# Stick-breaking attention rebuilt around sigmoids, a reversed multiplicative scan and PE transposes, with the head loop software-pipelined and the branch gate moved to one sigmoid

A Trainium2 kernel in Tile, reviewed for correctness before it was run.

## The reference

~~~python
import jax
import jax.numpy as jnp
from jax import lax
import numpy as np
D_MODEL = 1024
BATCH = 1
SEQ = 512
DEPTH = 1
SB_HEADS = 16
SB_HEAD_DIM = 64
SB_WIDTH = SB_HEADS * SB_HEAD_DIM
RET_HEADS = 4
RET_QK_DIM = 256
RET_V_DIM = 2 * RET_QK_DIM
RET_QK_WIDTH = RET_HEADS * RET_QK_DIM
RET_V_WIDTH = RET_HEADS * RET_V_DIM
N_BRANCH = 2
BLOCK = 128
D_FF = -(-8 * D_MODEL // (3 * 256)) * 256
ROPE_BASE = 10000.0
EPS = 1e-6
N_MOD = 6
IN_SPLITS = (SB_WIDTH, 2 * SB_WIDTH, 3 * SB_WIDTH,
             3 * SB_WIDTH + RET_QK_WIDTH,
             3 * SB_WIDTH + 2 * RET_QK_WIDTH,
             3 * SB_WIDTH + 2 * RET_QK_WIDTH + RET_V_WIDTH,
             3 * SB_WIDTH + 2 * RET_QK_WIDTH + 2 * RET_V_WIDTH)
IN_WIDTH = 3 * SB_WIDTH + 2 * RET_QK_WIDTH + 2 * RET_V_WIDTH + N_BRANCH * D_MODEL
kernel_name = 'hybrid_stickbreaking_retention_block'
def rmsnorm(t, g):
    tf = t.astype(jnp.float32)
    y = tf * lax.rsqrt(jnp.mean(tf * tf, axis=-1, keepdims=True) + EPS)
    return (y * g.astype(jnp.float32)).astype(t.dtype)
def head_rmsnorm(t):
    tf = t.astype(jnp.float32)
    return (tf * lax.rsqrt(jnp.mean(tf * tf, axis=-1, keepdims=True) + EPS)).astype(t.dtype)
def modulate(h, shift, scale):
    return h * (1.0 + scale[:, None, :]) + shift[:, None, :]
def rotary(t):
    s, d = t.shape[1], t.shape[-1]
    inv_freq = ROPE_BASE ** (-jnp.arange(0, d, 2, dtype=jnp.float32) / d)
    ang = jnp.arange(s, dtype=jnp.float32)[:, None] * inv_freq[None, :]
    cos = jnp.cos(ang)[None, :, None, :]
    sin = jnp.sin(ang)[None, :, None, :]
    t1, t2 = jnp.split(t.astype(jnp.float32), 2, axis=-1)
    return jnp.concatenate([t1 * cos - t2 * sin, t1 * sin + t2 * cos], axis=-1).astype(t.dtype)
def stick_breaking_attention(q, k, v):
    s_len = q.shape[2]
    scale = SB_HEAD_DIM ** -0.5
    outs = []
    for i in range(s_len // BLOCK):
        end = (i + 1) * BLOCK
        qb = q[:, :, i * BLOCK:end]
        kb = k[:, :, :end]
        vb = v[:, :, :end]
        z = jnp.einsum('bhtd,bhsd->bhts', qb, kb).astype(jnp.float32) * scale
        t_pos = i * BLOCK + jnp.arange(BLOCK)
        s_pos = jnp.arange(end)
        mask = s_pos[None, :] < t_pos[:, None]
        log_1m_beta = jnp.where(mask, jax.nn.log_sigmoid(-z), 0.0)
        after = lax.cumsum(log_1m_beta, axis=3, reverse=True) - log_1m_beta
        log_a = jax.nn.log_sigmoid(z) + after
        a = jnp.where(mask, jnp.exp(log_a), 0.0)
        outs.append(jnp.einsum('bhts,bhsd->bhtd', a.astype(v.dtype), vb))
    return jnp.concatenate(outs, axis=2)
def retention(q, k, v):
    out_dtype = v.dtype
    q = q.astype(jnp.float32)
    k = k.astype(jnp.float32)
    v = v.astype(jnp.float32)
    b, h, s_len, dk = q.shape
    dv = v.shape[-1]
    n_chunks = s_len // BLOCK
    log_gamma = jnp.log(1.0 - 2.0 ** (-5.0 - jnp.arange(h, dtype=jnp.float32)))
    idx = jnp.arange(BLOCK, dtype=jnp.float32)
    diff = idx[:, None] - idx[None, :]
    decay_mask = jnp.where(diff >= 0, jnp.exp(jnp.maximum(diff, 0.0) * log_gamma[:, None, None]), 0.0)
    query_decay = jnp.exp((idx + 1.0) * log_gamma[:, None])
    key_decay = jnp.exp((BLOCK - 1.0 - idx) * log_gamma[:, None])
    chunk_decay = jnp.exp(BLOCK * log_gamma)
    qc = q.reshape(b, h, n_chunks, BLOCK, dk)
    kc = k.reshape(b, h, n_chunks, BLOCK, dk)
    vc = v.reshape(b, h, n_chunks, BLOCK, dv)
    scores = jnp.einsum('bhncd,bhnmd->bhncm', qc, kc) * decay_mask[None, :, None]
    intra = jnp.einsum('bhncm,bhnme->bhnce', scores, vc)
    k_dec = kc * key_decay[None, :, None, :, None]
    def step(state, xs):
        q_i, k_i, v_i = xs
        cross = jnp.einsum('bhcd,bhde->bhce', q_i, state) * query_decay[None, :, :, None]
        state = state * chunk_decay[None, :, None, None] + jnp.einsum('bhcd,bhce->bhde', k_i, v_i)
        return state, cross
    xs = (jnp.moveaxis(qc, 2, 0), jnp.moveaxis(k_dec, 2, 0), jnp.moveaxis(vc, 2, 0))
    init = jnp.zeros((b, h, dk, dv), jnp.float32)
    _, cross = lax.scan(step, init, xs)
    out = intra + jnp.moveaxis(cross, 0, 2)
    return out.reshape(b, h, s_len, dv).astype(out_dtype)
def setup_inputs(seed: int = 0) -> dict:
    key = jax.random.key(seed)
    ks = jax.random.split(key, 14)
    def nrm(k, shape, fan_in):
        return jax.random.normal(k, shape, jnp.float32) * (fan_in ** -0.5)
    x = jax.random.normal(ks[0], (BATCH, SEQ, D_MODEL), jnp.float32)
    c = jax.random.normal(ks[1], (BATCH, D_MODEL), jnp.float32)
    w_ada = nrm(ks[2], (DEPTH, D_MODEL, N_MOD * D_MODEL), D_MODEL)
    b_ada = 0.02 * jax.random.normal(ks[3], (DEPTH, N_MOD * D_MODEL), jnp.float32)
    g_norm1 = 1.0 + 0.02 * jax.random.normal(ks[4], (DEPTH, D_MODEL), jnp.float32)
    w_in = nrm(ks[5], (DEPTH, D_MODEL, IN_WIDTH), D_MODEL)
    b_branch = 0.02 * jax.random.normal(ks[6], (DEPTH, N_BRANCH * D_MODEL), jnp.float32)
    w_proj_sb = nrm(ks[7], (DEPTH, SB_WIDTH, D_MODEL), SB_WIDTH)
    w_proj_ret = nrm(ks[8], (DEPTH, RET_V_WIDTH, D_MODEL), RET_V_WIDTH)
    w_out = nrm(ks[9], (DEPTH, D_MODEL, D_MODEL), D_MODEL)
    g_norm2 = 1.0 + 0.02 * jax.random.normal(ks[10], (DEPTH, D_MODEL), jnp.float32)
    w_ffn_in = nrm(ks[11], (DEPTH, D_MODEL, 2 * D_FF), D_MODEL)
    w_ffn_out = nrm(ks[12], (DEPTH, D_FF, D_MODEL), D_FF)
    g_final = 1.0 + 0.02 * jax.random.normal(ks[13], (D_MODEL,), jnp.float32)
    return {'x': x, 'c': c, 'w_ada': w_ada, 'b_ada': b_ada, 'g_norm1': g_norm1,
            'w_in': w_in, 'b_branch': b_branch, 'w_proj_sb': w_proj_sb,
            'w_proj_ret': w_proj_ret, 'w_out': w_out, 'g_norm2': g_norm2,
            'w_ffn_in': w_ffn_in, 'w_ffn_out': w_ffn_out, 'g_final': g_final}
def reference(x, c, w_ada, b_ada, g_norm1, w_in, b_branch, w_proj_sb, w_proj_ret,
              w_out, g_norm2, w_ffn_in, w_ffn_out, g_final):
    b, s_len, _ = x.shape
    c_act = jax.nn.silu(c)
    for l in range(DEPTH):
        mod = jnp.einsum('bd,de->be', c_act, w_ada[l]) + b_ada[l]
        shift1, scale1, gate1, shift2, scale2, gate2 = jnp.split(mod, N_MOD, axis=-1)
        hmix = modulate(rmsnorm(x, g_norm1[l]), shift1, scale1)
        proj = jnp.einsum('bsd,de->bse', hmix, w_in[l])
        sb_q, sb_k, sb_v, r_q, r_k, r_v, r_g, br = jnp.split(proj, IN_SPLITS, axis=-1)
        def sb_heads(t):
            return t.reshape(b, s_len, SB_HEADS, SB_HEAD_DIM).transpose(0, 2, 1, 3)
        o_sb = stick_breaking_attention(sb_heads(sb_q), sb_heads(sb_k), sb_heads(sb_v))
        o_sb = o_sb.transpose(0, 2, 1, 3).reshape(b, s_len, SB_WIDTH)
        rq = rotary(r_q.reshape(b, s_len, RET_HEADS, RET_QK_DIM))
        rk = rotary(r_k.reshape(b, s_len, RET_HEADS, RET_QK_DIM)) * (RET_QK_DIM ** -0.5)
        rv = r_v.reshape(b, s_len, RET_HEADS, RET_V_DIM)
        o_ret = retention(rq.transpose(0, 2, 1, 3), rk.transpose(0, 2, 1, 3), rv.transpose(0, 2, 1, 3))
        o_ret = head_rmsnorm(o_ret.transpose(0, 2, 1, 3)).reshape(b, s_len, RET_V_WIDTH)
        o_ret = jax.nn.silu(r_g) * o_ret
        g_sb, g_ret = jnp.split(jax.nn.sigmoid(br + b_branch[l]), N_BRANCH, axis=-1)
        merged = (g_sb * jnp.einsum('bse,ed->bsd', o_sb, w_proj_sb[l])
                  + g_ret * jnp.einsum('bse,ed->bsd', o_ret, w_proj_ret[l]))
        x = x + gate1[:, None, :] * jnp.einsum('bsd,de->bse', merged, w_out[l])
        hffn = modulate(rmsnorm(x, g_norm2[l]), shift2, scale2)
        a, u = jnp.split(jnp.einsum('bsd,df->bsf', hffn, w_ffn_in[l]), 2, axis=-1)
        x = x + gate2[:, None, :] * jnp.einsum('bsf,fd->bsd', jax.nn.silu(a) * u, w_ffn_out[l])
    return rmsnorm(x, g_final)
_drawn_inputs = setup_inputs
def setup_inputs(seed=0):
    import zlib
    import numpy as np
    out = dict(_drawn_inputs(seed))
    spreads = {}
    factors = {'g_norm1': 4.474, 'b_branch': 8.0, 'g_norm2': 4.448, 'g_final': 2.784}
    for name, (base, spread) in spreads.items():
        noise = np.random.default_rng([zlib.crc32(name.encode()), seed]).standard_normal(out[name].shape)
        drawn = base * np.exp(spread * noise) if base else spread * noise
        out[name] = jnp.asarray(drawn.astype(out[name].dtype))
    for name, factor in factors.items():
        out[name] = (out[name] * factor).astype(out[name].dtype)
    return out
~~~

## The kernel before

This version passed the check below.

Parts that the change does not touch are left out, as marked.

~~~python
from contextlib import ExitStack
import numpy as np
import concourse.bacc as _bacc
import concourse.bass as bass
import concourse.tile as tile
from concourse import mybir
from concourse._compat import with_exitstack
from concourse.bass_utils import run_bass_kernel_spmd
F32 = mybir.dt.float32
F32R = mybir.dt.float32r
I32 = mybir.dt.int32
AF = mybir.ActivationFunctionType
ALU = mybir.AluOpType
PSUM = bass.MemoryType.PSUM
DRAM = bass.MemoryType.DRAM
P = 128
D = 1024
S = 512
KT = D // P
SBH = 16
HD = 64
RH = 4
RK = 256
RV = 512
DFF = 2816
NF = DFF // P
EPS = 1e-6
WCOLS = 1024
C_Q, C_K, C_V = 0, 1024, 2048
C_RQ, C_RK, C_RV, C_RG, C_BR = 3072, 4096, 5120, 7168, 9216
PE_SHIFT = (0,)
FF_CHUNKS = ((0, 1), (1, 2), (3, 2), (5, 2), (7, 2), (9, 2))
def weight_plan():
# ... lines 34 to 36 left out
    def rng(a, n):
        return [(a, n)]
    for kt in range(KT):
        add(("start", kt), "w_in", kt * P, 1, [(C_RQ, 256), (C_RK, 256), (C_RV, 256)])
    groups = [(("vg", h), (C_RV + h * RV, C_RG + h * RV)) for h in range(1, RH)] + [("sv", (C_V, C_V + 512))]
    for name, cols in groups:
# ... lines 43 to 67 left out
    for p in range(NF // 2):
        for half, c in ((0, 0), (0, 1), (1, 1), (1, 0)):
            add(("ff", p, half, c), "w_ffn_in", half * 512, 4, rng(c * DFF + p * 256, 256))
    for c, (p0, n) in enumerate(FF_CHUNKS):
        for i in range(4):
            add(("fo", c, i), "w_ffn_out", p0 * 256, 2 * n, rng(i * 256, 256))
    return plan
BUFS = dict(raw=3, araw=2, whi=4, wlo=4, h=8, q=8, v=4, s=8, qp=2, o=8, t=7, ps=4, z=3, av=1, sm=12)
PLAN = weight_plan()
WIDX = {e[0]: n for n, e in enumerate(PLAN)}
ADA = (
    [(j, 8 + j) for j in range(8)]
    + [(16 + 2 * i, 17 + 2 * i) for i in range(4)]
    + [(24 + j, 32 + j) for j in range(8)]
    + [(40 + 2 * i, 41 + 2 * i) for i in range(4)]
)
SM_BADA, SM_G1, SM_G2, SM_GF, SM_BB, SM_C, SM_N = 0, 48, 56, 64, 72, 88, 96
GEO = ((0, 0, 0, 512), (1, 0, 128, 384), (2, 0, 256, 256), (2, 256, 256, 256))
BANKW = (512, 384, 512)
@with_exitstack
def kernel_body(
    ctx: ExitStack,
    tc: tile.TileContext,
    xT: bass.AP,
    wp: bass.AP,
    wada: bass.AP,
    smalls: bass.AP,
    consts: bass.AP,
    out: bass.AP,
):
    nc = tc.nc
    cpool = ctx.enter_context(tc.tile_pool(name="cpool", bufs=1))
    wpool = ctx.enter_context(tc.tile_pool(name="wpool", bufs=1))
    apool = ctx.enter_context(tc.tile_pool(name="apool", bufs=1))
    pspool = ctx.enter_context(tc.tile_pool(name="pspool", bufs=8, space=PSUM))
    dpool = ctx.enter_context(tc.tile_pool(name="dpool", bufs=1, space=DRAM))
    uid = [0]
    def nm(s):
        uid[0] += 1
        return f"{s}_{uid[0]}"
    def ps():
        return pspool.tile([P, S], F32, tag="ps", bufs=BUFS["ps"], name=nm("ps"))
    def psa():
        return pspool.tile([P, S], F32, tag="av", bufs=BUFS["av"], name=nm("av"))
    def psz():
        return pspool.tile([P, S], F32, tag="z", bufs=BUFS["z"], name=nm("z"))
    def pair(tag):
        return apool.tile([P, 2, S], F32R, tag=tag, bufs=BUFS[tag], name=nm(tag))
    def tmp():
        return apool.tile([P, S], F32, tag="t", bufs=BUFS["t"], name=nm("t"))
    def otile():
        return apool.tile([P, S], F32, tag="o", bufs=BUFS["o"], name=nm("o"))
    def small(n, dt=F32):
        return cpool.tile([P, n], dt, tag=f"sm{n}{dt}", bufs=BUFS["sm"], name=nm("sm"))
    def f(ap):
        return ap.bitcast(F32)
    NCON = 2 * P + 48
    con = cpool.tile([P, NCON], F32, name="con")
    def table(src):
        t = wpool.tile([P, WCOLS], F32, tag="wlo", bufs=BUFS["wlo"], name=nm("table"))
        nc.sync.dma_start(t[:, : src.shape[1]], src)
        return t
    sm = cpool.tile([P, SM_N], F32, name="sm")
    cact = wpool.tile([P, D], F32, tag="whi", bufs=BUFS["whi"], name="cact")
    nc.sync.dma_start(sm, smalls)
    xts = []
    for j in range(KT):
        xt = otile()
        nc.sync.dma_start(xt, xT[j * P : (j + 1) * P, :])
        xts.append(xt)
    ident = con[:, 0:P]
    gk = con[:, 2 * P : 2 * P + 16]
    gq = con[:, 2 * P + 16 : 2 * P + 32]
    gq2 = con[:, 2 * P + 32 : 2 * P + 48]
    nc.sync.dma_start(con[:, P:], consts[:, P:NCON])
    ones = cpool.tile([P, P], F32, name="ones")
    nc.vector.memset(ones, 1.0)
    eps = cpool.tile([P, 1], F32, name="eps")
    nc.vector.memset(eps, EPS)
    nc.gpsimd.affine_select(ident, ones, pattern=[[1, P]], compare_op=ALU.is_equal, fill=0.0, base=0,
                            channel_multiplier=-1)
    mod = cpool.tile([P, 48], F32, name="mod")
    ccol, g1b = mod[:, 0:KT], mod[:, KT : 2 * KT]
    negtri = cpool.tile([P, P], F32R, name="negtri")
    negones = cpool.tile([P, P], F32R, name="negones")
    nc.vector.tensor_scalar_mul(negones, ones, -1.0)
    def load_raw(src, n, tag="raw"):
        raw = wpool.tile([P, WCOLS], F32, tag=tag, bufs=BUFS[tag], name=nm(tag))
        nc.sync.dma_start(raw[:, :n], src[:, :n])
        return raw
    def split(dst_hi, dst_lo, src, scale=1.0, eng=None):
        nc.scalar.activation(dst_hi, src, AF.Copy, scale=scale)
        if isinstance(scale, float) and scale == 1.0:
            return (eng or nc.vector).tensor_sub(dst_lo, src, f(dst_hi))
        return nc.vector.scalar_tensor_tensor(
            dst_lo, src, scale, f(dst_hi), op0=ALU.mult, op1=ALU.subtract
        )
    last_low = [None]
    def weight(key, eng=None):
# ... lines 167 to 171 left out
        hi = wpool.tile([P, WCOLS], F32R, tag="whi", bufs=BUFS["whi"], name=nm("whi"))
        lo = wpool.tile([P, WCOLS], F32R, tag="wlo", bufs=BUFS["wlo"], name=nm("wlo"))
        last_low[0] = split(hi[:, :n], lo[:, :n], raw[:, :n], eng=eng)
        v = lambda t: t[:, :n].rearrange("p (k c) -> p k c", k=nk)
        return v(hi), v(lo)
    def mm(o, lhs, rhs, start, stop):
        return nc.tensor.matmul(o, lhs, rhs, start=start, stop=stop, skip_group_check=True).ins
    def mm3(o, lh, ll, rh, rl, start, stop):
        mm(o, lh, rh, start, False)
        mm(o, lh, rl, False, False)
        mm(o, ll, rh, False, stop)
    def gemm(o, w, acts, start=True, stop=True, t0=0, t1=S, ks=None):
        hi, lo = w
        n = len(acts)
        for k in ks or range(n):
            a = acts[k]
            ah, al = a if isinstance(a, tuple) else (a[:, 0, :], a[:, 1, :])
            mm3(o, hi[:, k, :], lo[:, k, :], ah[:, t0:t1], al[:, t0:t1],
                start and k == 0, stop and k == n - 1)
    def ada(n):
        pair_cols = []
        for half, c in enumerate(ADA[n]):
            if n < KT:
                raw = apool.tile([P, D], F32, tag="s", bufs=BUFS["s"], name=nm("sraw"))
# ... lines 196 to 204 left out
        return pair_cols
    def gain(scale, g):
        a = small(1)
        nc.vector.scalar_tensor_tensor(a, scale, 1.0, g, op0=ALU.add, op1=ALU.mult)
        return a
    def sumsq(x, acc, eng=None):
        sq = tmp()[:, : x.shape[-1]]
        nc.scalar.activation(sq, x, AF.Square)
        if acc is None:
# ... lines 214 to 216 left out
    def colsum(o, sq, first=True, last=True):
        for b in range(4):
            mm(o[:, b : b + 1], sq[:, b * P : (b + 1) * P], ones[:, 0:1],
               first and b == 0, last and b == 3)
    def rsqrt(v):
        y, t, w = (small(4)[:, : v.shape[-1]] for _ in range(3))
        nc.vector.tensor_scalar(
            y.bitcast(I32), v.bitcast(I32), 1, None, op0=ALU.logical_shift_right
        )
        nc.vector.tensor_scalar(
            y.bitcast(I32), y.bitcast(I32), -1, 0x5F1FFFF9, op0=ALU.mult, op1=ALU.add
        )
        k = 0.703952253
        nc.vector.tensor_mul(t, y, y)
        nc.vector.tensor_mul(t, t, v)
        nc.vector.scalar_tensor_tensor(y, t, 2.38924456, y, op0=ALU.subtract, op1=ALU.mult)
        nc.vector.tensor_mul(t, y, y)
        nc.vector.scalar_tensor_tensor(w, t, k * k, v, op0=ALU.mult, op1=ALU.mult)
        nc.vector.tensor_scalar(t, w, 0.375, -1.25, op0=ALU.mult, op1=ALU.add)
        nc.vector.tensor_mul(t, t, w)
        nc.vector.scalar_tensor_tensor(y, t, 1.875, y, op0=ALU.add, op1=ALU.mult)
        return y, -k
    def rsqrt_act(v):
        y, t, w = (small(4)[:, : v.shape[-1]] for _ in range(3))
        nc.scalar.activation(w, v, AF.Ln)
        nc.scalar.activation(y, w, AF.Exp, scale=-0.5)
        nc.vector.scalar_tensor_tensor(t, y, -0.5, y, op0=ALU.mult, op1=ALU.mult)
        nc.vector.tensor_mul(t, t, v)
        nc.vector.scalar_tensor_tensor(y, t, 1.5, y, op0=ALU.add, op1=ALU.mult)
        return y, 1.0
    HALVES = (slice(0, 256), slice(256, 512))
    def rsqrt_rows(o, out):
        both = tmp()
        y, t = both[:, 0:256], both[:, 256:512]
        nc.scalar.activation(t, o, AF.Ln, scale=1.0 / D, bias=eps)
        nc.scalar.activation(y, t, AF.Exp, scale=-0.5)
        nc.vector.scalar_tensor_tensor(t, y, -0.5 / D, y, op0=ALU.mult, op1=ALU.mult)
        nc.vector.scalar_tensor_tensor(t, o, D * EPS, t, op0=ALU.add, op1=ALU.mult)
        nc.vector.scalar_tensor_tensor(out, t, 1.5, y, op0=ALU.add, op1=ALU.mult)
    def ln_exp_tables():
        return tc.keep_in_program_order(
            nc.scalar.preload_act_table_set("natural_log_exp_and_others")
        )
    last_diag = [None]
    def bcast(yc, o=None):
        y, cst = yc
        o = o or psz()
        for b in range(4):
            dg = cpool.tile([P, P], F32, tag="diag", bufs=3, name=nm("diag"))
            last_diag[0] = nc.vector.tensor_scalar(
                dg, ident, y[:, b : b + 1], cst, op0=ALU.mult, op1=ALU.mult
            )
            mm(o[:, b * P : (b + 1) * P], ones, dg, b == 0, b == 3)
        return o
    def rms(o, n):
        v = small(4)
        nc.vector.tensor_scalar(v, o[:, 0:4], 1.0 / n, EPS, op0=ALU.mult, op1=ALU.add)
        return rsqrt_act(v)
    def modulated(x, r, a, sh):
        xn = tmp()
        nc.vector.tensor_mul(xn, x, r)
        nc.scalar.activation(xn, xn, AF.Identity, bias=sh, scale=a)
        h = pair("h")
        split(h[:, 0, :], h[:, 1, :], xn)
        return h
    def ada_load(n):
        res = {}
        for half in (1, 0) if n == 0 else (0, 1):
            raw = apool.tile([P, D], F32, tag="s", bufs=BUFS["s"], name=nm("sraw"))
# ... lines 286 to 288 left out
    def start_weight(kt):
        raw = load_raw(wp[WIDX[("start", kt)]], 768)
        hi = wpool.tile([P, WCOLS], F32R, tag="whi", bufs=BUFS["whi"], name=nm("whi"))
        lo = wpool.tile([P, WCOLS], F32R, tag="wlo", bufs=BUFS["wlo"], name=nm("wlo"))
        return raw[:, :768], hi[:, :768], lo[:, :768]
    raws, wts = {}, {}
    for kt in range(2):
        raws[kt] = ada_load(kt)
        wts[kt] = start_weight(kt)
    cols_, mods, ts, hs = {}, {}, {}, []
    def dot(n, half):
        col = small(1)
        raw = raws[n][half]
        nc.vector.scalar_tensor_tensor(
            raw, raw, 1.0, cact, op0=ALU.mult, op1=ALU.mult, accum_out=col
        )
        cols_[n, half] = col
# ... lines 306 to 327 left out
    ALL = slice(0, S)
# ... lines 329 to 341 left out
    with tc.manual_schedule(engines={nc.vector.engine, nc.scalar.engine, nc.tensor.engine}):
# ... lines 343 to 357 left out
        def keep_busy(n, busy=busy):
            for _ in range(n):
                mm(busy, negones, negones[:, 0:1].to_broadcast([P, S]), True, True)
        keep_busy(16)
        sq = {}
        for j in range(KT):
# ... lines 364 to 368 left out
            if j == 4:
                nc.vector.tensor_copy(cact[:, 0:S], cb[0])
            elif j == 6:
                nc.scalar.activation(cact[:, S:], cb[1], AF.Copy)
            if 0 < j < 6:
                nc.vector.tensor_add(sq[0], sq[0], sq[j])
        ssq = []
        for hv in HALVES:
            o = psz()[:, 0:256]
            for j in (0, 6, 7):
                mm(o, ones, sq[j][:, hv], j == 0, j == 7)
            ssq.append(o)
        dot(0, 1)
        r1 = tmp()
# ... lines 383 to 390 left out
        for hv in HALVES:
            nc.scalar.activation(ts[0][:, hv], ts[0][:, hv], AF.Identity, bias=mods[0, 0])
        hs.append(pair("h"))
        w_hi(1)
        qk_ps = [ps() for _ in range(3)] + [psa()]
        v_ps = [psz() for _ in range(2)]
        def qk_products(w, act, hv, start=False, stop=False):
            for i in range(4):
                mm(qk_ps[i][:, hv], w[:, i * P : (i + 1) * P], act[:, hv], start, stop)
        def v_products(act, w, blocks, start=False, stop=False):
            for b in blocks:
                o = v_ps[b // 2][:, (b % 2) * 256 : (b % 2) * 256 + 256]
                mm(o, act[:, b * P : (b + 1) * P], w[:, 512:768],
                   start and b % 2 == 0, stop and b % 2 == 1)
        for kt in range(KT):
            if kt == 3:
                nc.vector.tensor_copy(negtri, con[:, P : 2 * P])
            nx = kt + 1
            if nx + 1 < KT:
                raws[nx + 1] = ada_load(nx + 1)
                wts[nx + 1] = start_weight(nx + 1)
            if nx < KT and nx not in PE_SHIFT:
                dot(nx, 0)
            if kt:
                h_lo(kt)
            raw, hi, lo = wts[kt]
            ah, al = hs[kt][:, 0, :], hs[kt][:, 1, :]
            z = kt == KT - 1
            if kt == 0:
                for n, hv in enumerate(HALVES):
                    qk_products(raw, ts[0], hv, n == 0)
                    v_products(ts[0], raw, (2 * n, 2 * n + 1), True)
            else:
# ... lines 424 to 430 left out
                v_products(al, hi, range(4), False, z)
            if kt == 5:
                nc.scalar.activation(hs[0][:, 0, :], ts[0], AF.Copy)
            elif z:
                nc.vector.tensor_sub(hs[0][:, 1, :], ts[0], f(hs[0][:, 0, :]))
            if nx < KT:
# ... lines 437 to 442 left out
            if nx + 1 < KT:
                w_hi(nx + 1)
    rope = table(consts[:, NCON : NCON + 2 * S])
    cosT, sinT = rope[:, 0:S], rope[:, S : 2 * S]
    o_sb = [None] * 8
    sbq, sbk, sbv = {}, {}, {}
    def sb_qk_store(p, qp, kp):
        qhl, khl = pair("qp"), pair("qp")
        split(qhl[:, 0, :], qhl[:, 1, :], qp, 0.125)
        split(khl[:, 0, :], khl[:, 1, :], kp)
        kt_ = pair("q")
        for hf in range(2):
            r = slice(hf * HD, hf * HD + HD)
            qt = pair("q")
            nc.sync.dma_start(f(qt[0:HD]), f(qhl[r]))
            nc.sync.dma_start(f(qt[HD:P]), f(qhl[r]))
            nc.sync.dma_start(f(kt_[0:HD, hf, :]), f(khl[r, 0, :]))
            nc.sync.dma_start(f(kt_[HD:P, hf, :]), f(khl[r, 1, :]))
            sbq[2 * p + hf] = qt
            sbk[2 * p + hf] = kt_[:, hf, :]
    def sb_qk(p):
        qp, kp = ps(), ps()
        gemm(qp, weight(("sq", p)), hs)
        gemm(kp, weight(("sk", p)), hs)
        sb_qk_store(p, qp, kp)
    def causal(t, bank):
        op = ALU.is_ge
        def sel(ap, n, base):
            nc.gpsimd.affine_select(
                ap, ap, pattern=[[1, n]], compare_op=op, fill=0.0, base=base,
                channel_multiplier=-1,
            )
        sel(t[:, 0:P], P, 0)
        if bank == 2:
            sel(t[:, 256:512], 256, -P)
    def sb_head(h):
        q, k, vt = sbq[h], sbk[h], sbv[h // 4]
        z = [psz(), psz(), psz()]
        for j in (3, 2, 1, 0):
            bank, c, t0, w = GEO[j]
            for i in range(2):
                head_pe[h] = mm(z[bank][:, c : c + w], k[:, j * P : (j + 1) * P], q[:, i, t0:S],
                                i == 0 and j != 2, i == 1)
        sp = {}
        for bank in (2, 1, 0):
            w = BANKW[bank]
            zb = z[bank][:, :w]
            m = S if bank == 2 else P
            nc.vector.tensor_tensor(zb[:, :m], zb[:, :m], maskc[:, :m], op=ALU.min)
            t = tmp()[:, :w]
            nc.vector.tensor_scalar(
                t.bitcast(I32), zb.bitcast(I32), -(2**31), None, op0=ALU.bitwise_or
            )
            nc.scalar.activation(t, t, AF.Exp)
            nc.scalar.activation(t, t, AF.Ln, bias=1.0)
            nc.vector.scalar_tensor_tensor(t, zb, 0.0, t, op0=ALU.max, op1=ALU.add)
            hl = pair("s")
            split(hl[:, 0, :w], hl[:, 1, :w], t)
            sp[bank] = hl
            if bank == 2:
                t2 = t
        late = apool.tile([P, S], F32R, tag="t", bufs=BUFS["t"], name=nm("late")).rearrange("p (a b) -> p a b", a=2)
        nc.vector.tensor_add(t2[:, 0:256], t2[:, 0:256], t2[:, 256:512])
        split(late[:, 0, 0:256], late[:, 1, 0:256], t2[:, 0:256])
        avs = {}
        for bank in (2, 1, 0):
            for j in (3, 2) if bank == 2 else (bank,):
                _, c, t0, w = GEO[j]
                terms = [(negtri, t0, sp[bank][:, :, c : c + w])]
                if j == 2:
                    terms.append((negones, 256, sp[2][:, :, 256:512]))
                elif j < 2:
                    if j == 0:
                        terms.append((negones, P, sp[1][:, :, 0:384]))
                    terms.append((negones, 256, late[:, :, 0:256]))
                for lhs, tt, x in terms:
                    for i in range(2):
                        mm(z[bank][:, c + tt - t0 : c + w], lhs, x[:, i, :], False, False)
            w = BANKW[bank]
            t = tmp()[:, :w]
            nc.scalar.activation(t, z[bank][:, :w], AF.Exp)
            hl = pair("s")
            split(hl[:, 0, :w], hl[:, 1, :w], t)
            avs[bank] = hl
        o = psa()
        r, hf = (h % 4) // 2, h % 2
        for j in (3, 2, 1, 0):
            bank, c, t0, w = GEO[j]
            v = vt[j // 2][:, j % 2, r * 256 + hf * P : r * 256 + hf * P + P]
            for i in range(2):
                mm(o[:, t0:S], v, avs[bank][:, i, c : c + w], j == 3 and i == 0, j == 0 and i == 1)
        u, u2 = tmp(), tmp()
        nc.scalar.activation(u, o, AF.Copy)
        own, oth = (slice(0, HD), slice(HD, P)) if hf == 0 else (slice(HD, P), slice(0, HD))
        nc.sync.dma_start(u2[own], u[oth])
        nc.vector.tensor_add(o_sb[h // 2][own], u[own], u2[own])
    head_pe = {}
    def sb_pair(p):
        o_sb[p] = otile()
        sb_head(2 * p)
        sb_head(2 * p + 1)
    def ret_qk(h, banks=None):
        res = []
        for key in ("rq", "rk"):
            if banks:
                p1, p2 = banks.pop(0), banks.pop(0)
            else:
                p1, p2 = ps(), ps()
                gemm(p1, weight((key, h, 0)), hs)
                gemm(p2, weight((key, h, 1)), hs)
            for c1, c2, op in ((cosT, sinT, ALU.subtract), (sinT, cosT, ALU.add)):
# ... lines 554 to 556 left out
                nc.vector.tensor_tensor(m1, m1, m2, op=op)
                hl = pair("q")
                split(hl[:, 0, :], hl[:, 1, :], m1)
                res.append(hl)
        return res
    def tok_proj(banks, ws):
        for half in range(2):
            hi, lo = weight(ws[half])
            for k in range(4):
                h = hs[half * 4 + k]
                a, z = half == 0 and k == 0, half == 1 and k == 3
                for b in range(4):
                    c = slice(b * P, (b + 1) * P)
                    o = banks[b // 2][:, (b % 2) * 256 : (b % 2) * 256 + 256]
                    mm(o, h[:, 0, c], hi[:, k, :], a and b % 2 == 0, False)
                    mm(o, h[:, 0, c], lo[:, k, :], False, False)
                    mm(o, h[:, 1, c], hi[:, k, :], False, z and b % 2 == 1)
    def tok_proj_wide(banks, ws):
        for part, key in enumerate(ws):
            hi, lo = weight(key)
            for k in range(2):
                h = hs[2 * part + k]
                a, z = part == 0 and k == 0, part == 3 and k == 1
                for b in range(4):
                    c = slice(b * P, (b + 1) * P)
# ... lines 582 to 584 left out
    def ret_v(h, first, between):
        vt = [pair("v") for _ in range(4)]
        for i in range(2):
            if i == 1:
# ... lines 589 to 618 left out
    def ret_scale(h, ssq):
# ... lines 620 to 624 left out
        return y
    def ret_out(h, st, vt):
        banks = [psz(), psz(), psz(), psa()]
        ssq = small(4)
# ... lines 629 to 638 left out
    def ret_silu(h):
# ... lines 640 to 642 left out
        for o in banks:
            sg = tmp()
            nc.scalar.activation(sg, o, AF.Silu)
            sgs.append(sg)
        return sgs
    def ret_gate(h, banks, y, sgs, between=lambda: None):
        for b, (o, sg) in enumerate(zip(banks, sgs)):
            nc.vector.scalar_tensor_tensor(sg, o, y[:, b : b + 1], sg, op0=ALU.mult, op1=ALU.mult)
        ys = []
        for e, o in enumerate((psz(), psz(), psz(), psa())):
            for b, sg in enumerate(sgs):
                nc.tensor.transpose(o[:, b * P : (b + 1) * P], sg[:, e * P : (e + 1) * P], ident)
            hl = pair("s")
            ins = split(hl[:, 0, :], hl[:, 1, :], o)
            ys.append(hl)
            between()
            if e % 2 and h:
                ada_after(ins)
        return ys
    spill = dpool.tile([8, P, S], F32, name="spill")
    gspill = dpool.tile([8, P, S], F32, name="gspill")
    vspill = dpool.tile([8, P, 2, S], F32, name="vspill")
    def ret_proj(h, ys, before=lambda i: None):
        for i in range(4):
# ... lines 667 to 669 left out
            for c in range(2):
                o = ps()
                gemm(o, (hi[:, :, c * P : (c + 1) * P], lo[:, :, c * P : (c + 1) * P]), ys)
                t = otile()
                nc.scalar.activation(t, o, AF.Copy)
                if h == 0:
                    nc.sync.dma_start(spill[2 * i + c], t)
                else:
                    nc.gpsimd.dma_start(spill[2 * i + c], t, accum_op=ALU.add)
            if h in (1, 2):
                ada_after(low)
    def gate(i):
        o = ps()
        gemm(o, weight(("br", i)), hs)
        two = wpool.tile([P, WCOLS], F32, tag="araw", bufs=BUFS["araw"], name=nm("g"))
        g = two[:, :S]
        nc.vector.tensor_scalar(g, o, sm[:, SM_BB + i : SM_BB + i + 1], -80.0, op0=ALU.add, op1=ALU.max)
        nc.scalar.activation(g, g, AF.Exp, scale=-1.0)
        nc.scalar.activation(g, g, AF.Ln, bias=1.0)
        nc.scalar.activation(g, g, AF.Exp, scale=-1.0)
        return g, two[:, S:]
    def ret_mix(d):
        g, r = gate(8 + d)
        nc.sync.dma_start(r, spill[d])
        nc.vector.tensor_mul(g, g, r)
        nc.sync.dma_start(spill[d], g)
    def sb_mix(d):
        nc.sync.dma_start(gspill[d], gate(d)[0])
    gains2 = []
    later = list(range(8, 24))
    def ada_after(ins):
        with tc.issue_after(ins.ins):
            n = later.pop(0)
            sh, sc = ada(n)
            if 12 <= n < 20:
                j = n - 12
                gains2.append((gain(sc, sm[:, SM_G2 + j : SM_G2 + j + 1]), sh))
    def quarter(tag):
        return pair(tag).rearrange("p a b -> p (a b)")
    def tiles(t):
        return t.rearrange("p (k c) -> p k c", k=4)
    def raw_quarter(tag):
        return apool.tile([P, 2 * S], F32, tag=tag, bufs=BUFS[tag], name=nm(tag))
    def wtile(tag):
        if tag in ("s", "h", "q", "v"):
            return quarter(tag)
        return wpool.tile([P, WCOLS], F32R, tag=tag, bufs=BUFS[tag], name=nm(tag))
    def low_dma(src, hi, lo):
        nc.scalar.activation(lo, f(hi), AF.Copy, scale=-1.0)
        nc.gpsimd.dma_start(f(lo), src, accum_op=ALU.add)
        return hi, lo
    def split_dma(src, hi, lo):
# ... lines 722 to 728 left out
    def sv_acts():
# ... lines 730 to 734 left out
        def each(dst, op, src, kh, th, lo, swap=False):
            for k, a in enumerate(part_of(lo, kh, th)):
                d = slice(k * 256, k * 256 + 256)
                x, y = src[:, d] if src is not None else f(part_of(0, kh, th)[k]), f(a)
                nc.vector.tensor_tensor(dst[:, d], *((y, x) if swap else (x, y)), op=op)
        def parts(t, tag):
            n = 2 if tag == "o" else 4
            his, los = [], []
            for k in range(0, 4, n):
                hi, lo = (
                    apool.tile([P, n * 256], F32R, tag=tag, bufs=BUFS[tag], name=nm(tag)) for _ in range(2)
# ... lines 746 to 775 left out
    def sv_raw(name, half, c, piece, tag):
        if tag == "s":
            r = raw_quarter(tag)
        else:
            r = wpool.tile([P, WCOLS], F32, tag=tag, bufs=BUFS[tag], name=nm(tag))
# ... lines 781 to 819 left out
    PI = range(2)
# ... lines 821 to 883 left out
    st = {}
    vt = ret_v(0, v_ps, lambda: st.update(ret_scores(0, qk)))
    sgs = ret_silu(0)
    steps = sv_acts()
    sacts = next(steps)
    for _ in steps:
        pass
    outs = ret_out(0, st, vt)
    for h in range(3):
        ys = ret_gate(h, *outs, sgs)
        qk = ret_qk(h + 1)
        st, outs = {}, []
        vt = lambda: [rvts[b] for b in range(4)]
        seven(("vg", h + 1), h, lambda: ys, rv_store, lambda: st.update(ret_scores(h + 1, qk)),
              lambda: outs.extend(ret_out(h + 1, st, vt())))
        sgs = [rsgs[b] for b in range(4)]
    act_table = ln_exp_tables()
    seven("sv", 3, lambda: ret_gate(3, *outs, sgs), sv_store, first=True)
    maskc = table(consts[:, NCON + 2 * S :])
    def sb_v(g):
        sbv[g] = [pair("v") for _ in PI]
        for n, vt in enumerate(sbv[g]):
            nc.sync.dma_start(f(vt), vspill[2 * (g - 2) + n])
    sbv.update({g: [vts[g, n] for n in PI] for g in PI})
    mixes = [(ret_mix, d) for d in range(8)] + [(sb_mix, d) for d in range(8)]
    def mix(n):
        for _ in range(n):
            fn, d = mixes.pop(0)
            fn(d)
    for p in PI:
        sb_qk(p)
        with tc.issue_after(act_table.ins):
            mix(1)
    for g, n in enumerate((2, 2, 4, 6)):
        if g > 1:
            sb_v(g)
        for p in (2 * g, 2 * g + 1):
            o_sb[p] = otile()
            for h in (2 * p, 2 * p + 1):
                with tc.issue_after(act_table.ins):
                    sb_head(h)
        if g < 3:
            sb_qk(2 * g + 2)
            mix(n // 2)
            sb_qk(2 * g + 3)
            mix(n - n // 2)
        else:
            mix(n)
    acts = []
    for j in range(8):
        hl = pair("q" if j < 4 else "s")
        split(hl[:, 0, :], hl[:, 1, :], o_sb[j])
        acts.append(hl)
    ms = []
    for d in range(8):
        o = ps()
        gemm(o, weight(("ps", d)), acts)
# ... lines 941 to 944 left out
        nc.vector.tensor_add(t, t, r)
        hl = pair("h")
        ins = split(hl[:, 0, :], hl[:, 1, :], t)
        ms.append(hl)
        if later:
            ada_after(ins)
    def half_colsum(sq, half):
        o = psz()
        for b in range(2):
            c = half.start + b * P
            mm(o[:, b : b + 1], sq[:, c : c + P], ones[:, 0:1], b == 0, b == 1)
        return o
    def half_scale(o, then=lambda: None):
        v = small(4)[:, 0:2]
        nc.vector.tensor_scalar(v, o[:, 0:2], 1.0 / D, EPS, op0=ALU.mult, op1=ALU.add)
        then()
        y, cst = rsqrt_act(v)
        dgs = []
        for b in range(2):
            dg = cpool.tile([P, P], F32, tag="diag", bufs=3, name=nm("diag"))
            nc.vector.tensor_scalar(dg, ident, y[:, b : b + 1], cst, op0=ALU.mult, op1=ALU.mult)
            dgs.append(dg)
        return dgs
    def half_bcast(dgs):
        r = psz()
        for b in range(2):
            mm(r[:, b * P : (b + 1) * P], ones, dgs[b], b == 0, b == 1)
# ... lines 972 to 975 left out
    def residual(d, o, gcol, hv=slice(0, S)):
        return nc.vector.scalar_tensor_tensor(
            x1[d][:, hv], o[:, hv], mod[:, gcol + d : gcol + d + 1], x1[d][:, hv],
            op0=ALU.mult, op1=ALU.add,
        )
    for d in range(8):
# ... lines 982 to 994 left out
    def load_ff(p, half, c, tag):
# ... lines 996 to 999 left out
        r = wpool.tile([P, WCOLS], F32, tag=tag, bufs=BUFS[tag], name=nm(tag))
        nc.sync.dma_start(r, wp[WIDX["ff", p, half, c]])
        return r
    SUM = {5: ((0, 1), (0, 0)), 6: ((1, 1), 5), 4: ((1, 0), 6), 7: ((1, 1), (0, 1))}
# ... lines 1004 to 1043 left out
    SEVEN = {1: "A11", 2: "A12", 3: "S4", 4: "A22", 5: "S1", 6: "S2", 7: "S3"}
    part = {}
    def product(p, n, o, first, last, at=None, then=None, late=None):
        hi, lo = (tiles(t) for t in ready.pop((p, n)))
        ah, al = acts7[SEVEN[n]]
# ... lines 1049 to 1125 left out
    NP, NC, AHEAD = NF // 2, len(FF_CHUNKS), 5
    chunk_of = {p: c for c, (p0, n) in enumerate(FF_CHUNKS) for p in range(p0, p0 + n)}
    ff_acts = {c: [] for c in range(NC)}
    FIRST = [(0, 1), (0, 2), (1, 1), (0, 4), (1, 2), (0, 6), (0, 5), (0, 7)]
# ... lines 1130 to 1324 left out
    FULL, LAST = range(3), range(3, 8)
# ... lines 1326 to 1333 left out
    with tc.manual_schedule(engines={nc.vector.engine, nc.scalar.engine, nc.tensor.engine}):
# ... lines 1335 to 1342 left out
        gfh = cpool.tile([P, P], F32, tag="diag", bufs=3, name=nm("gfh"))[:, 0:8]
# ... lines 1344 to 1358 left out
        fin = [wpool.tile([P, WCOLS], F32, tag="araw", bufs=BUFS["araw"], name=nm("fin")) for _ in range(2)]
# ... lines 1360 to 1375 left out
        add_square(sqs[7], h0)
        s0, s1 = psz()[:, 0:256], psz()[:, 0:256]
        for d in FULL:
            gained(d)
# ... lines 1380 to 1414 left out
        norm(range(7, 8))
def host_constants():
    half = RK // 2
    inv_freq = (np.float32(10000.0) ** (-np.arange(0, RK, 2, dtype=np.float32) / np.float32(RK)))
    ang = (np.arange(S, dtype=np.float32)[:, None] * inv_freq[None, :]).astype(np.float32)
    cos, sin = np.cos(ang).T, np.sin(ang).T
    assert cos.shape == (half, S)
    ident = np.eye(P)
    r = np.arange(P)
    negtri = -(r[:, None] >= r[None, :]).astype(np.float32)
    gamma = 1.0 - 2.0 ** (-5.0 - np.arange(RH))
    pos = np.arange(4)[None, :] * P + r[:, None] - 256.0
    gk = np.concatenate([g ** (-pos) / 16.0 for g in gamma], 1)
    gq = np.concatenate([g ** pos for g in gamma], 1)
    gq2 = np.concatenate([g ** (2 * pos) / RV for g in gamma], 1)
    far = np.float32(1e30)
    tri = np.where(r[None, :] > r[:, None], far, -far)
    mask = np.concatenate([tri, np.full((P, P), far), np.full((P, P), -far), tri], 1)
    return np.ascontiguousarray(
        np.concatenate([ident, negtri, gk, gq, gq2, cos, sin, mask], 1).astype(np.float32)
    )
def pack(arrs):
    wp = np.zeros((len(PLAN), P, WCOLS), np.float32)
    for n, (_, src, r0, nk, cols) in enumerate(PLAN):
        w = arrs[src][0]
        parts = [w[r0 : r0 + nk * P, c : c + m] for c, m in cols]
        blk = np.concatenate(parts, 1) if len(parts) > 1 else parts[0]
        m = blk.shape[1]
        wp[n, :, : nk * m] = blk.reshape(nk, P, m).transpose(1, 0, 2).reshape(P, nk * m)
    w = arrs["w_ada"][0]
    order = [c for ab in ADA for c in ab]
    wada = np.stack([np.ascontiguousarray(w[:, c * P : (c + 1) * P].T) for c in order])
    for n in PE_SHIFT:
        nat = w[:, n * P : (n + 1) * P].reshape(KT, P, P)
        wada[2 * n] = nat.transpose(1, 0, 2).reshape(P, D)
    cols = lambda v: np.asarray(v, np.float32).reshape(-1, P).T
    smalls = np.concatenate(
        [cols(arrs["b_ada"][0]), cols(arrs["g_norm1"][0]),
         cols(arrs["g_norm2"][0]), cols(arrs["g_final"]), cols(arrs["b_branch"][0]),
         cols(arrs["c"][0])], 1)
    return {
        "xT": np.ascontiguousarray(arrs["x"][0].T),
        "wp": wp,
        "wada": wada,
        "smalls": np.ascontiguousarray(smalls),
        "consts": host_constants(),
    }
def kernel(**inputs):
    arrs = {k: np.asarray(v) for k, v in inputs.items()}
    ins = pack(arrs)
    nc = _bacc.Bacc("TRN2", target_bir_lowering=False, num_devices=1)
    aps = [nc.dram_tensor(n, a.shape, mybir.dt.from_np(a.dtype), kind="ExternalInput").ap()
           for n, a in ins.items()]
    o = nc.dram_tensor("out_0_dram", (D, S), F32, kind="ExternalOutput").ap()
    with tile.TileContext(nc) as tc:
        kernel_body(tc, *aps, o)
    if not nc.is_finalized():
        nc.finalize()
    r = run_bass_kernel_spmd(nc, [ins], core_ids=[0])
    return np.ascontiguousarray(np.asarray(r.results[0]["out_0_dram"]).T)[None]
~~~

## The change

The change computes stick-breaking weights directly as beta times a suffix product of (1 - beta), instead of summing softplus terms with triangular matmuls and exponentiating. Scores are produced with queries on partitions. ScalarE makes sigmoid(z) and sigmoid(-z), and one reversed `tensor_tensor_scan` per tile forms the products while an identity table supplies the causal reset. The weights are transposed on the PE for the value product. Each head is split into `sb_front` and `sb_back` so that the front of head h overlaps the back of head h-1, and one sigmoid table set serves both heads and gates.

~~~diff
--- before.py
+++ after.py
@@ -82,9 +82,11 @@
     + [(40 + 2 * i, 41 + 2 * i) for i in range(4)]
 )
 SM_BADA, SM_G1, SM_G2, SM_GF, SM_BB, SM_C, SM_N = 0, 48, 56, 64, 72, 88, 96
 GEO = ((0, 0, 0, 512), (1, 0, 128, 384), (2, 0, 256, 256), (2, 256, 256, 256))
-BANKW = (512, 384, 512)
+SEG = ((0, 1, 384, 896), (1, 2, 0, 0), (2, 1, 0, 512), (3, 0, 0, 0))
+TGEO = ((0, 0), (1, 0), (2, 0), (1, 384))
+TBANKW = (512, 512, 256)
 @with_exitstack
 def kernel_body(
     ctx: ExitStack,
     tc: tile.TileContext,
@@ -120,9 +122,9 @@
     def small(n, dt=F32):
         return cpool.tile([P, n], dt, tag=f"sm{n}{dt}", bufs=BUFS["sm"], name=nm("sm"))
     def f(ap):
         return ap.bitcast(F32)
-    NCON = 2 * P + 48
+    NCON = P + 48
     con = cpool.tile([P, NCON], F32, name="con")
     def table(src):
         t = wpool.tile([P, WCOLS], F32, tag="wlo", bufs=BUFS["wlo"], name=nm("table"))
         nc.sync.dma_start(t[:, : src.shape[1]], src)
@@ -135,11 +137,11 @@
         xt = otile()
         nc.sync.dma_start(xt, xT[j * P : (j + 1) * P, :])
         xts.append(xt)
     ident = con[:, 0:P]
-    gk = con[:, 2 * P : 2 * P + 16]
-    gq = con[:, 2 * P + 16 : 2 * P + 32]
-    gq2 = con[:, 2 * P + 32 : 2 * P + 48]
+    gk = con[:, P : P + 16]
+    gq = con[:, P + 16 : P + 32]
+    gq2 = con[:, P + 32 : P + 48]
     nc.sync.dma_start(con[:, P:], consts[:, P:NCON])
     ones = cpool.tile([P, P], F32, name="ones")
     nc.vector.memset(ones, 1.0)
     eps = cpool.tile([P, 1], F32, name="eps")
@@ -147,9 +149,8 @@
     nc.gpsimd.affine_select(ident, ones, pattern=[[1, P]], compare_op=ALU.is_equal, fill=0.0, base=0,
                             channel_multiplier=-1)
     mod = cpool.tile([P, 48], F32, name="mod")
     ccol, g1b = mod[:, 0:KT], mod[:, KT : 2 * KT]
-    negtri = cpool.tile([P, P], F32R, name="negtri")
     negones = cpool.tile([P, P], F32R, name="negones")
     nc.vector.tensor_scalar_mul(negones, ones, -1.0)
     def load_raw(src, n, tag="raw"):
         raw = wpool.tile([P, WCOLS], F32, tag=tag, bufs=BUFS[tag], name=nm(tag))
@@ -252,8 +253,10 @@
         nc.scalar.activation(y, t, AF.Exp, scale=-0.5)
         nc.vector.scalar_tensor_tensor(t, y, -0.5 / D, y, op0=ALU.mult, op1=ALU.mult)
         nc.vector.scalar_tensor_tensor(t, o, D * EPS, t, op0=ALU.add, op1=ALU.mult)
         nc.vector.scalar_tensor_tensor(out, t, 1.5, y, op0=ALU.add, op1=ALU.mult)
+    def sigmoid_tables():
+        return tc.keep_in_program_order(nc.scalar.preload_act_table_set("sigmoid_and_others"))
     def ln_exp_tables():
         return tc.keep_in_program_order(
             nc.scalar.preload_act_table_set("natural_log_exp_and_others")
         )
@@ -402,10 +405,8 @@
                 o = v_ps[b // 2][:, (b % 2) * 256 : (b % 2) * 256 + 256]
                 mm(o, act[:, b * P : (b + 1) * P], w[:, 512:768],
                    start and b % 2 == 0, stop and b % 2 == 1)
         for kt in range(KT):
-            if kt == 3:
-                nc.vector.tensor_copy(negtri, con[:, P : 2 * P])
             nx = kt + 1
             if nx + 1 < KT:
                 raws[nx + 1] = ada_load(nx + 1)
                 wts[nx + 1] = start_weight(nx + 1)
@@ -474,74 +475,67 @@
             )
         sel(t[:, 0:P], P, 0)
         if bank == 2:
             sel(t[:, 256:512], 256, -P)
-    def sb_head(h):
-        q, k, vt = sbq[h], sbk[h], sbv[h // 4]
+    def sticks():
+        sets = []
+        for _ in range(2):
+            big, rest = [raw_quarter("s") for _ in range(2)], tmp()
+            for t in big:
+                nc.gpsimd.memset(t[:, 511:1024:512], 0.0)
+                nc.gpsimd.memset(t[:, 895:896], 0.0)
+            nc.gpsimd.memset(rest[:, 255:512:256], 0.0)
+            sets.append((big[0], rest[:, 0:256], big[1], rest[:, 256:512]))
+        return sets
+    def sb_front(h):
+        q, k = sbq[h], sbk[h]
         z = [psz(), psz(), psz()]
-        for j in (3, 2, 1, 0):
-            bank, c, t0, w = GEO[j]
-            for i in range(2):
-                head_pe[h] = mm(z[bank][:, c : c + w], k[:, j * P : (j + 1) * P], q[:, i, t0:S],
-                                i == 0 and j != 2, i == 1)
-        sp = {}
-        for bank in (2, 1, 0):
-            w = BANKW[bank]
-            zb = z[bank][:, :w]
-            m = S if bank == 2 else P
-            nc.vector.tensor_tensor(zb[:, :m], zb[:, :m], maskc[:, :m], op=ALU.min)
-            t = tmp()[:, :w]
-            nc.vector.tensor_scalar(
-                t.bitcast(I32), zb.bitcast(I32), -(2**31), None, op0=ALU.bitwise_or
-            )
-            nc.scalar.activation(t, t, AF.Exp)
-            nc.scalar.activation(t, t, AF.Ln, bias=1.0)
-            nc.vector.scalar_tensor_tensor(t, zb, 0.0, t, op0=ALU.max, op1=ALU.add)
+        for i, bank, c, _ in reversed(SEG):
+            w = (i + 1) * P
+            for n in range(2):
+                head_pe[h] = mm(z[bank][:, c : c + w], q[:, n, i * P : (i + 1) * P], k[:, 0:w],
+                                n == 0 and c == 0, n == 1)
+        n4, n1, b4, b1 = stick_sets[h % 2]
+        for segs in ((3,), (2, 0), (1,)):
+            for (t4, t1), scale in (((n4, n1), -1.0), ((b4, b1), 1.0)):
+                for i, bank, c, at in (SEG[i] for i in segs):
+                    w = (i + 1) * P - 1
+                    t = t1 if i == 1 else t4
+                    nc.scalar.activation(t[:, at : at + w], z[bank][:, c : c + w], AF.Sigmoid, scale=scale)
+        for n, b, d in ((n4, b4, diag), (n1, b1, diag[:, 640:896])):
+            w = n.shape[-1]
+            nc.vector.tensor_tensor_scan(n[:, ::-1], n[:, ::-1], d[:, ::-1], 0.0, op0=ALU.mult, op1=ALU.max)
+            nc.vector.tensor_mul(b[:, 0 : w - 1], b[:, 0 : w - 1], n[:, 1:w])
+        return b4, b1
+    def sb_back(h, b4, b1):
+        vt = sbv[h // 4]
+        at = [psz(), psz(), psz()]
+        for i, _, _, a in reversed(SEG):
+            t = b1 if i == 1 else b4
+            for j in range(i + 1):
+                bank, c = TGEO[j]
+                c += (i - j) * P
+                nc.tensor.transpose(at[bank][:, c : c + P], t[:, a + j * P : a + (j + 1) * P], ident)
+        avs = []
+        for bank in range(3):
+            w = TBANKW[bank]
             hl = pair("s")
-            split(hl[:, 0, :w], hl[:, 1, :w], t)
-            sp[bank] = hl
-            if bank == 2:
-                t2 = t
-        late = apool.tile([P, S], F32R, tag="t", bufs=BUFS["t"], name=nm("late")).rearrange("p (a b) -> p a b", a=2)
-        nc.vector.tensor_add(t2[:, 0:256], t2[:, 0:256], t2[:, 256:512])
-        split(late[:, 0, 0:256], late[:, 1, 0:256], t2[:, 0:256])
-        avs = {}
-        for bank in (2, 1, 0):
-            for j in (3, 2) if bank == 2 else (bank,):
-                _, c, t0, w = GEO[j]
-                terms = [(negtri, t0, sp[bank][:, :, c : c + w])]
-                if j == 2:
-                    terms.append((negones, 256, sp[2][:, :, 256:512]))
-                elif j < 2:
-                    if j == 0:
-                        terms.append((negones, P, sp[1][:, :, 0:384]))
-                    terms.append((negones, 256, late[:, :, 0:256]))
-                for lhs, tt, x in terms:
-                    for i in range(2):
-                        mm(z[bank][:, c + tt - t0 : c + w], lhs, x[:, i, :], False, False)
-            w = BANKW[bank]
-            t = tmp()[:, :w]
-            nc.scalar.activation(t, z[bank][:, :w], AF.Exp)
-            hl = pair("s")
-            split(hl[:, 0, :w], hl[:, 1, :w], t)
-            avs[bank] = hl
+            split(hl[:, 0, :w], hl[:, 1, :w], at[bank][:, :w])
+            avs.append(hl)
         o = psa()
         r, hf = (h % 4) // 2, h % 2
         for j in (3, 2, 1, 0):
-            bank, c, t0, w = GEO[j]
+            bank, c = TGEO[j]
+            w = S - j * P
             v = vt[j // 2][:, j % 2, r * 256 + hf * P : r * 256 + hf * P + P]
             for i in range(2):
-                mm(o[:, t0:S], v, avs[bank][:, i, c : c + w], j == 3 and i == 0, j == 0 and i == 1)
+                mm(o[:, j * P : S], v, avs[bank][:, i, c : c + w], j == 3 and i == 0, j == 0 and i == 1)
         u, u2 = tmp(), tmp()
         nc.scalar.activation(u, o, AF.Copy)
         own, oth = (slice(0, HD), slice(HD, P)) if hf == 0 else (slice(HD, P), slice(0, HD))
         nc.sync.dma_start(u2[own], u[oth])
         nc.vector.tensor_add(o_sb[h // 2][own], u[own], u2[own])
     head_pe = {}
-    def sb_pair(p):
-        o_sb[p] = otile()
-        sb_head(2 * p)
-        sb_head(2 * p + 1)
     def ret_qk(h, banks=None):
         res = []
         for key in ("rq", "rk"):
             if banks:
@@ -682,12 +676,9 @@
         o = ps()
         gemm(o, weight(("br", i)), hs)
         two = wpool.tile([P, WCOLS], F32, tag="araw", bufs=BUFS["araw"], name=nm("g"))
         g = two[:, :S]
-        nc.vector.tensor_scalar(g, o, sm[:, SM_BB + i : SM_BB + i + 1], -80.0, op0=ALU.add, op1=ALU.max)
-        nc.scalar.activation(g, g, AF.Exp, scale=-1.0)
-        nc.scalar.activation(g, g, AF.Ln, bias=1.0)
-        nc.scalar.activation(g, g, AF.Exp, scale=-1.0)
+        nc.scalar.activation(g, o, AF.Sigmoid, bias=sm[:, SM_BB + i : SM_BB + i + 1])
         return g, two[:, S:]
     def ret_mix(d):
         g, r = gate(8 + d)
         nc.sync.dma_start(r, spill[d])
@@ -896,11 +887,12 @@
         vt = lambda: [rvts[b] for b in range(4)]
         seven(("vg", h + 1), h, lambda: ys, rv_store, lambda: st.update(ret_scores(h + 1, qk)),
               lambda: outs.extend(ret_out(h + 1, st, vt())))
         sgs = [rsgs[b] for b in range(4)]
-    act_table = ln_exp_tables()
+    act_table = sigmoid_tables()
     seven("sv", 3, lambda: ret_gate(3, *outs, sgs), sv_store, first=True)
-    maskc = table(consts[:, NCON + 2 * S :])
+    diag = table(consts[:, NCON + 2 * S :])
+    stick_sets = sticks()
     def sb_v(g):
         sbv[g] = [pair("v") for _ in PI]
         for n, vt in enumerate(sbv[g]):
             nc.sync.dma_start(f(vt), vspill[2 * (g - 2) + n])
@@ -913,23 +905,28 @@
     for p in PI:
         sb_qk(p)
         with tc.issue_after(act_table.ins):
             mix(1)
-    for g, n in enumerate((2, 2, 4, 6)):
-        if g > 1:
-            sb_v(g)
-        for p in (2 * g, 2 * g + 1):
-            o_sb[p] = otile()
-            for h in (2 * p, 2 * p + 1):
-                with tc.issue_after(act_table.ins):
-                    sb_head(h)
-        if g < 3:
-            sb_qk(2 * g + 2)
-            mix(n // 2)
-            sb_qk(2 * g + 3)
-            mix(n - n // 2)
-        else:
-            mix(n)
+    fronts = {}
+    def heads(h):
+        with tc.issue_after(act_table.ins):
+            if h < 16:
+                fronts[h] = sb_front(h)
+            if h:
+                if h % 8 == 1 and h > 8:
+                    sb_v(2)
+                    sb_v(3)
+                if h % 2:
+                    o_sb[h // 2] = otile()
+                sb_back(h - 1, *fronts.pop(h - 1))
+    for h in range(17):
+        heads(h)
+        p = h // 2 + 2
+        if h % 2 == 0 and p < 8:
+            sb_qk(p)
+        elif h % 2 and mixes:
+            mix(1 if p < 8 else len(mixes) if h == 15 else 4)
+    ln_exp_tables()
     acts = []
     for j in range(8):
         hl = pair("q" if j < 4 else "s")
         split(hl[:, 0, :], hl[:, 1, :], o_sb[j])
@@ -1420,19 +1417,16 @@
     cos, sin = np.cos(ang).T, np.sin(ang).T
     assert cos.shape == (half, S)
     ident = np.eye(P)
     r = np.arange(P)
-    negtri = -(r[:, None] >= r[None, :]).astype(np.float32)
     gamma = 1.0 - 2.0 ** (-5.0 - np.arange(RH))
     pos = np.arange(4)[None, :] * P + r[:, None] - 256.0
     gk = np.concatenate([g ** (-pos) / 16.0 for g in gamma], 1)
     gq = np.concatenate([g ** pos for g in gamma], 1)
     gq2 = np.concatenate([g ** (2 * pos) / RV for g in gamma], 1)
-    far = np.float32(1e30)
-    tri = np.where(r[None, :] > r[:, None], far, -far)
-    mask = np.concatenate([tri, np.full((P, P), far), np.full((P, P), -far), tri], 1)
+    diag = np.concatenate([np.zeros((P, 384)), ident, np.zeros((P, 256)), ident, ident], 1)
     return np.ascontiguousarray(
-        np.concatenate([ident, negtri, gk, gq, gq2, cos, sin, mask], 1).astype(np.float32)
+        np.concatenate([ident, gk, gq, gq2, cos, sin, diag], 1).astype(np.float32)
     )
 def pack(arrs):
     wp = np.zeros((len(PLAN), P, WCOLS), np.float32)
     for n, (_, src, r0, nk, cols) in enumerate(PLAN):
~~~

## The check

The check is the build for the chip, then a run in the instruction-level simulator with its race detector on. The run must end, and the outputs must be finite and agree with the reference within bounds. The ways it can end:

A. it passes
B. a data race: two accesses to the same memory (SBUF, PSUM or DRAM) that nothing orders, a PSUM bank conflict among them
C. a semaphore race: a wait that different increments can meet, or an increment or clear that is not ordered with a wait and can change what the wait sees
D. deadlock or hang: instructions wait on each other for ever, whether the build finds the cycle, the simulator stops, or the run times out
E. NaN or inf turns up in an output or on the way
F. wrong values: finite, but they differ from the reference by more than the check allows
G. a read of memory that was never written or still holds another tile's data, or an access out of bounds
H. the build refuses the kernel: no space, an operand or instruction that the hardware rules do not allow, or a check of the builder such as low-precision accumulation
I. the chip stops the program with an error

## The review, before the run

**Scan and mask (least trusted).**
- The recurrence is state = max(n * state, d), run from the last column down with initial 0.0.
- Within a segment the state stays 0 for s > t. It becomes 1 at s = t through the identity in `diag`, then multiplies sigmoid(-z). `b[:, 0:w-1] *= n[:, 1:w]` therefore gives beta(s) times the product over s < j < t, and 0 for s >= t.
- `diag` is 384 zeros, I, 256 zeros, I, I, which is 1024 columns. The identities lie at 384, 768 and 896. Segments 3, 2 and 0 occupy 0:512, 512:896 and 896:1024, so these match. `diag[:, 640:896]` is 128 zeros then I, which is right for segment 1.

**Segment seams.**
- The sigmoids write (i+1)*128-1 columns. The gaps are 511, 895 and 1023 in the wide tiles, and 255 and 511 in `rest`. Exactly these are memset, so nothing unwritten is read.
- The scan overwrites n at a gap with d, so partition 127 holds 1 there on later trips. The next scan computes max(1 * state, 1) with state <= 1, which is still 1.
- b at a gap stays 0 times something, so N[896] = 1 for p = 0 does not leak into column 895.

**PSUM.**
- In `sb_front`, i=2 starts bank 1 and clears its bits. i=0 then writes 384:512 without start, so it overwrites and then accumulates.
- The transposes fill bank 0 with 4 blocks, bank 1 with 3+1 and bank 2 with 2, matching `TBANKW` (512, 512, 256). `ret_gate` already packs four transposes into one bank.
- In the value product, j=3 starts on 384:512. Lower j find clear bits on their new columns and set bits on the old ones. The Trainium skill's "PSUM — Partial Sum Buffer" gives this rule for disjoint columns after one clear.
- `z` has 3 banks. The front's three are freed by its sigmoids, then the back's three by its splits. Both releases come earlier in program order than the next need.

**Slots, in program order.**
- `s`: 4 held by `sticks` plus 3 `avs` makes 7 of 8. The sticks are free before `acts` takes 4.
- `t`: 2 held plus `u` and `u2` makes 4 of 7.
- `q`: after `sb_qk(p)` at h = 2(p-2), 3p+3 are allocated and 3p-5 freed, so 8 of 8 are live. This is exact, and every release comes from a front already traced.
- `v`: `sb_v(2)` and `sb_v(3)` at h=9 need all four slots. Their last reader is the back of head 7, traced at h=8.
- `o`: eight `o_sb` tiles, as before. `wlo`: `diag` replaces `maskc`, one slot each.

**Loop counts.** Mixes are 2+6+4+4 = 16. `sb_qk` covers p = 2..7, each two pairs ahead of use. `fronts.pop(h-1)` ends with head 15 at h=16.

**Reuse in flight.** Set h%2 is rewritten by front h+2, traced after back h. The same tile objects are accessed, so the framework orders sigmoid writes after the multiply and the transposes.

**Constants.** `NCON` = 176 equals ident + 48, and cos, sin and diag follow. Host and kernel offsets agree. No remaining shown line uses `negtri`, `maskc` or `BANKW`; the omitted lines cannot be checked.

**Numerics.** sigmoid(±z) is finite for large |z|, and products only underflow towards 0, as in the reference. The Trainium skill's "ScalarE: Activation LUTs" lists a 40 ULP budget for sigmoid against 400 for exp, so precision should not fall. The gate is sigmoid(o + bias) from PSUM with no overflow path. Table preloads affect cost; loads are otherwise placed automatically.

**Operand legality.** `n[:, ::-1]` is a step of -1, written in place over `data0`. The Trainium skill's SBUF page reports backward-step VectorE reads on silicon. The remaining doubts are whether the builder accepts the slice and whether dependency tracking bounds it correctly. Both scan inputs start at partition 0 and are fp32.

Chances: A 78%, B 4%, C 1%, D 4%, E 1%, F 4%, G 2%, H 5%, I 1%.

Forecast: A.

## The result

The version passed the check. It also gave the right result on a Trainium2 chip.

## Which parts matter

Each of these was run through the same check:

- the change without its part at lines 139 to 151 (from `gk = con[:, 2 * P : 2 * P + 16]`) of the kernel before: was refused by the build ("IndexError: slice (Some(256), Some(272), None) for dimension 1 is out of range [0, 176] for [128, 176] /   line 1465, in kernel: kernel_body(tc, *aps, o) /   line 141, in kernel_body: gk = con[:, 2 * P : 2 * P + 16]")

## Why

The version passed the check and gave the right result on a Trainium2 chip. One run with a part left out is shown. The rest below is read from the code, and each slip is not run unless marked.

**Two generations of stick tiles.** `heads(h)` traces `sb_front(h)` before `sb_back(h - 1, ...)`. So the tiles of head h-1 must survive the front of head h, and `stick_sets[h % 2]` gives them a different set. Head h+2 reuses set h%2, and its front is traced after the back of head h, so its sigmoids follow those transposes. With a single set, the back of head h-1 would be traced after the front of head h had overwritten it. Tracking by program order would then give finite wrong values.

**Seams of the scan.** Three segments share one 1024-column scan. Sigmoids write (i+1)*128-1 columns, which leaves 511, 895 and 1023, and 255 and 511 in `rest`. The memsets in `sticks` fill exactly these.
- In n, the zero at a gap multiplies away the state that arrives from the segment on the right.
- The scan then leaves 1 there on partition 127, and 0 on the others. On later trips partition 127 gets max(1 * state, 1), which stays 1 while state is at most 1. The other partitions still reset to 0.
- In b, the gap stays 0: it is multiplied by a finite number, or not at all in the last column.

A sigmoid one column wider would overwrite the zero, and a row could carry the next segment's product across the seam. Without the memset the first scan would read bytes that the tile had never written.

**Causal mask.** `diag` puts identities at 384, 768 and 896, where segments 3, 2 and 0 have s = t. The slice `diag[:, 640:896]` is 128 zeros and an identity, which fits segment 1. The multiply by `n[:, 1:w]` makes the mask strict. With `n[:, 0:w-1]` instead, the product would include column s itself.

**PSUM bits.** `reversed(SEG)` runs i=2 before i=0 in bank 1. The i=2 start clears the bank's bits. The i=0 group, whose `c` is 384, never starts, so its first matmul overwrites and its second adds. In forward order i=0 would come first, without a start, and could add onto old data. Its bits would then depend on the bank's earlier user.

**Slots.**
- The `s` tag carries 4 stick tiles and 3 `avs`, so 7 of 8.
- The `q` tag reaches 8 of 8 after each `sb_qk` in the loop. At h=0 there are 9 tiles written, and one is finished with, the `qt` of head 0. Computing pairs one step earlier would need a slot whose last reader is traced later.
- The four `v` slots are refilled at h=9, after the back of head 7 at h=8. A refill of all four at h=5 would come before the backs of heads 4 to 7, which still read two of those slots.

**Constant layout.** Dropping `negtri` shrinks `NCON` to 176 and moves the decay tables. The run without the moved offsets was refused at `gk` with "out of range [0, 176] for [128, 176]". That shows the two edits must travel together, and that the build catches an offset beyond the tile. A wrong offset inside the tile would not be caught this way (not run).

**What is not settled.** No run isolates the scan, the double set or the loop order. The placement of the two table preloads is not tested as a matter of correctness. The error bounds and margins are not shown, so how much the compounded sigmoid error uses up is unknown.

## On a chip

The chip run reported here already closes the question of right values for that run, including the real sigmoid tables and the reversed in-place `tensor_tensor_scan`. It does not speak for other inputs or for rare timing between engines. This rests on the reported run and the code; no log or margin of that run is shown.

## The review in hindsight

The forecast was right. What decided it was working out the scan at its seams over repeated trips, above all "max(1 * state, 1) with state <= 1", together with exact slot counts for `q`, `s` and `v`.

Two supports were weaker than they read. "The Trainium skill's SBUF page reports backward-step VectorE reads on silicon" concerns a step of one whole row backwards, not the unit step of -1 in `n[:, ::-1]`. It therefore does not vouch for this operand. The mode conditions for VectorE, which allow a step of ±1 for 16-bit tensors, are nearer, though these operands are fp32.

The numerics line compared a 40 ULP sigmoid with a 400 ULP exp and concluded that precision "should not fall". The old code added up to several hundred log terms and exponentiated the sum, while the new one multiplies up to several hundred sigmoids, so in both the errors of single terms accumulate. Comparing the budgets of single calls does not settle that; it needed an estimate over the whole product, and none was given.

## What to carry to other kernels

When a constant table loses a block, move the tile width, every slice into it and the host concatenation together. The run above shows that a slice past the new width is refused, but that refusal says nothing about a wrong slice within it. When two accumulation groups are open at once in a PSUM bank on the same partitions, check that their columns are disjoint and that any start flag belongs to the first matmul issued there (with no start at all, the region must be memset to 0 first), because on the chip, and in the simulator under `skip_group_check=True` as here, a later start clears the other's bits without an error.
